# A change to a kernel

A Trainium2 kernel in raw Bass. Each change is traced through the code before it is run; then its result is given, and at the end why.

## The inputs

From the reference program:

~~~python
D_MODEL = 1024
BATCH = 1
SEQ = 512
DEPTH = 1
HEAD_DIM = 64
ATT_SLOTS = 8
DIL_PATTERNS = ((128, 1), (512, 4), (2048, 16))
N_DIL = 3
ATT_SUBHEADS = ATT_SLOTS * N_DIL
ATT_BLOCK = 128
ATT_Q = ATT_SUBHEADS * HEAD_DIM
ATT_KV = ATT_SLOTS * HEAD_DIM
ALIBI_MAX_EXP = 8.0
CONV_CH = 512
CONV_K = 31
MLSTM_HEADS = 4
MLSTM_DH = 128
MLSTM_W = MLSTM_HEADS * MLSTM_DH
MLSTM_CONV_K = 4
MLSTM_CHUNK = 128
N_BRANCH = 3
N_GROUPS_MOE = 4
EXPERTS_PER_GROUP = 8
N_EXPERTS = N_GROUPS_MOE * EXPERTS_PER_GROUP
TOP_K = 2
D_EXPERT = 256
MOE_BLOCK = 128
PLE_DIM = 256
EPS = 1e-6
SPLITS = (ATT_Q, ATT_KV, ATT_KV, 2 * CONV_CH, MLSTM_W, MLSTM_W, MLSTM_W, MLSTM_W,
          MLSTM_HEADS, MLSTM_HEADS, N_BRANCH * D_MODEL)
D_IN = sum(SPLITS)
SPLIT_IDX = tuple(int(c) for c in np.cumsum(SPLITS)[:-1])
kernel_name = "hybrid_dilated_conv_mlstm_hmoe"
~~~

The reference program's inputs, by name, type and shape:

~~~text
x: float32 [1, 512, 1024]
p: float32 [1, 1, 512, 256]
g_mix: float32 [1, 1024]
w_in: float32 [1, 1024, 8712]
conv_w: float32 [1, 31, 512]
conv_b: float32 [1, 512]
conv_ln_g: float32 [1, 512]
conv_ln_b: float32 [1, 512]
mlstm_conv_w: float32 [1, 4, 1024]
mlstm_conv_b: float32 [1, 1024]
mlstm_i_bias: float32 [1, 4]
mlstm_f_bias: float32 [1, 4]
w_br_att: float32 [1, 512, 1024]
w_br_conv: float32 [1, 512, 1024]
w_br_mlstm: float32 [1, 512, 1024]
w_out: float32 [1, 1024, 1024]
g_ffn: float32 [1, 1024]
w_router_g: float32 [1, 1024, 4]
b_router_g: float32 [1, 4]
w_router_e: float32 [1, 1024, 32]
b_router_e: float32 [1, 32]
w_exp_gate: float32 [1, 32, 1024, 256]
w_exp_up: float32 [1, 32, 1024, 256]
w_exp_down: float32 [1, 32, 256, 1024]
g_ple: float32 [1, 1024]
w_ple_gate: float32 [1, 1024, 1024]
w_ple_proj: float32 [1, 256, 1024]
g_final: float32 [1024]
~~~

## The kernel

This version passes the check below. Parts that the changes do not touch are left out, as marked.

~~~python
from contextlib import ExitStack
import numpy as np
import concourse.bass as bass
from concourse import mybir
F32 = mybir.dt.float32
F32R = mybir.dt.float32r
I32 = mybir.dt.int32
ALU = mybir.AluOpType
ACT = mybir.ActivationFunctionType
AXX = mybir.AxisListType.X
P = 128
D = 1024
SEQ = 512
T = SEQ // P
# ... lines 15 to 22 left out
MCONV_K = 4
DH = 128
NGROUP, PER_GROUP = 4, 8
NEXP = NGROUP * PER_GROUP
HID = 256
PLE = 256
EPS = 1e-6
# ... lines 30 to 35 left out
NBLK = 48
OVER = NBLK - NEXP
# ... lines 38 to 40 left out
ROWS = 4
# ... lines 42 to 52 left out
G_MIX, G_FFN, G_PLE, CONV_W, CONV_B, LN_G, LN_B, MCONV, EPS_COL, IF_BIAS, NCHAN = (
    0, 8, 16, 24, 148, 152, 156, 160, 200, 201, 202)
def constants():
# ... lines 56 to 59 left out
    row, col = np.arange(P)[:, None], np.arange(P)[None, :]
    put("ident", row == col)
    put("upper", row < col)
    put("ones", 1.0)
    put("mean", 1.0 / CH)
    put("causal", np.where(row > col, BIG, 0.0))
# ... lines 66 to 74 left out
    put("iota48", np.arange(NBLK)[None])
# ... lines 76 to 82 left out
    put("ids", (2 * ids - 2 * OUT_OF_RANGE).reshape(P, 4 * T))
    put("slot64", np.arange(P)[None] % BLK)
    put("nowhere", 2 * OUT_OF_RANGE + (row >= BLK))
# ... lines 86 to 92 stand in the diff
    with ExitStack() as ctx:
        offset_of = {}
        def sb(name, shape, dt=F32):
            offset_of[name] = -(-nc.sbuf_base // 32) * 32
            return ctx.enter_context(nc.sbuf_tensor(name, shape, dt))
        def sem(name):
            return ctx.enter_context(nc.semaphore(name))
        x_sb = sb("x_sb", [P, T, D])
        hT = sb("hT", [P, KD, SEQ])
        mT = sb("mT", [P, KD, SEQ])
        cst = sb("cst", [P, NCONST])
        chn = sb("chn", [P, NCHAN])
        yT = sb("yT", [P, 3, ROUNDS, SEQ])
        arena = sb("arena", [P, 128 * 256])
        def parts_in(name, tensor, shape, skip=0):
            return nc.alloc_sbuf_tensor_at(name, shape, F32R, offset=offset_of[tensor] + 4 * skip)
        x_parts = parts_in("x_parts", "x_sb", [P, T * D])
# ... lines 110 to 114 left out
        r_b = sb("r_b", [P, 36])
        small = sb("small", [P, 96])
# ... lines 117 to 181 left out
        ple_rows = [Place(at, memory).take(D) for at, memory in ((16, yflat), (20, yflat), (16, arena), (20, arena))]
        x_flat = x_sb[:, :, :].rearrange("p t d -> p (t d)")
        hT_flat = hT[:, :, :].rearrange("p k s -> p (k s)")
        up_w = [Place(16).take(4096), yflat[:, 0:4096]] + [Place(at).take(4096) for at in (48, 88, 0, 64)] + [hT_flat]
        down_w = [Place(32).take(2048), yflat[:, 4096:6144]] + [Place(at).take(2048) for at in (40, 112, 104)]\
            + [x_flat[:, 0:2 * D], x_flat[:, 2 * D:4 * D]]
# ... lines 188 to 194 left out
        work = cst[:, 5 * P:5 * P + 1792]
        xT = [work[:, b * 512:(b + 1) * 512].rearrange("p (k h s) -> p k h s", k=KD // 2, h=2) for b in range(2)]
        h_high, h_low = mT_parts, hT_parts
        wtm_high = x_parts[:, 0:3 * D].rearrange("p (k c) -> p k c", k=KD)
        w_if_high = x_parts[:, 0:KD * 36].rearrange("p (k c) -> p k c", k=KD)
        w_if_low_parts = Place(16, low_parts).take(KD, 36)
        cm_high = [cm_high_b, x_parts[:, 3 * D:4 * D]]
        gate_high = [x_parts[:, br * D:(br + 1) * D] for br in range(3)]
# ... lines 203 to 207 left out
        wb_high = [x_parts[:, 3 * D:3 * D + 512], x_parts[:, 3 * D + 512:4 * D], Place(30, y_parts).take(4 * P)]
        hx = [work[:, 1024 + b * P:1024 + (b + 1) * P].rearrange("p (j s) -> p j s", j=2) for b in range(2)]
        sgx = [work[:, 1280 + b * P:1280 + (b + 1) * P] for b in range(2)]
        hs = [work[:, 1536 + b * P:1536 + (b + 1) * P] for b in range(2)]
# ... lines 212 to 218 stand in the diff
        merged_low = parts_in("merged_low", "arena", [P, KD, SEQ])
        merged_high = mT_parts
        sg6 = Place(76).take(2, D)
        pl = Place(96)
        yk01, yk23 = pl.take(2, 2, D), Place(56).take(2, 2, D)
        yk = [yk01[:, 0], yk01[:, 1], yk23[:, 0], yk23[:, 1]]
        gfin_sb = Place(84).take(D)
        turn_banks = ((PA, PB), (S_1, S_4), (S_16, TR), (OUT, MM))
# ... lines 227 to 233 stand in the diff
        wr_sb = sb("wr_sb", [P, KD, 36])
        rl = sb("rl", [P, T, 36])
        le = sb("le", [P, T, NEXP])
        oh = sb("oh", [P, 2, T, NEXP])
        tmp = sb("tmp", [P, 8, NEXP])
        oh4 = sb("oh4", [P, T, NGROUP])
        k_swapped = nc.alloc_sbuf_tensor_at("k_swapped", [P, SEQ], F32, offset=offset_of["le"])
        t4 = sb("t4", [P, T, NGROUP])
        cc = sb("cc", [P, T + 1, NEXP])
        rank_terms = sb("rank_terms", [P, 2, 2, NEXP])
        best = sb("best", [P, T, 8])
        best_at = sb("best_at", [P, 8], mybir.dt.uint32)
        best_index = sb("best_index", [P, 8])
        ov = sb("ov", [P, 3, NEXP])
        per = sb("per", [P, 12, 2, T])
# ... lines 249 to 270 stand in the diff
        den = small[:, 40:48]
        rden = small[:, 48:56]
        ucol = sb("ucol", [P, T, 4])
        ecol = sb("ecol", [P, T, 4])
        square_halves, mean_halves = small[:, 58:62], small[:, 62:66]
        first_square, first_mean = small[:, 56:57], small[:, 57:58]
        slope_now = sb("slope_now", [P, 6])
        md = sb("md", [P, 2, T])
# ... lines 279 to 299 left out
        x2_spilled = sem("x2_spilled")
# ... lines 301 to 358 left out
        merge_step = sem("merge_step")
        merged = sem("merged")
        wo_loaded = sem("wo_loaded")
# ... lines 362 to 373 stand in the diff
        table_ready = sem("table_ready")
        pw_loaded = sem("pw_loaded")
        ple_mm = sem("ple_mm")
# ... lines 377 to 384 left out
        gate_sig = sem("gate_sig")
# ... lines 386 to 390 left out
        y_scaled = sem("y_scaled")
# ... lines 392 to 419 left out
        takes_wait = sb("takes_wait", [1, 4])
        block = ctx.enter_context(nc.Block())
        @block.sync
        def _(sp):
            sp.dma_start(chn[:, :], chan).then_inc(chan_loaded, 16)
            for t in range(T):
                sp.dma_start(x_sb[:, t, :], x[t * P:(t + 1) * P, :]).then_inc(x_loaded[t], 16)
# ... lines 427 to 456 left out
            def gate_weights(slot, dt):
                sp.dma_start(wg[slot], w_gate[dt, :, :, :]).then_inc(mw_loaded[slot], 16)
            def branch_weights(slot, dt):
                sp.dma_start(wb[slot], w_branch[dt, :, :, :]).then_inc(bw_loaded[slot], 16)
# ... lines 461 to 471 left out
            def up_weights_in_halves(n):
                for half in range(2):
                    part = slice(half * 2048, (half + 1) * 2048)
# ... lines 475 to 483 left out
            for t in range(T):
                if t == T - 1:
                    sp.wait_ge(branch_done, 3 * KD - 1)
                sp.dma_start(x_sb[:, t, :], x[t * P:(t + 1) * P, :]).then_inc(x_loaded[t], 16)
# ... lines 488 to 494 left out
            sp.wait_ge(x2_mm, T)
            up_weights(2)
            up_weights(3)
# ... lines 498 to 509 stand in the diff
                    sp.wait_ge(x2_turned, T + 2)
                    down_weights(5)
# ... lines 512 to 518 stand in the diff
            sp.wait_ge(x2_spilled, T * 16)
            sp.wait_ge(x2_turned, 2 * T + 1)
            down_weights(6)
# ... lines 522 to 528 stand in the diff
                    sp.wait_ge(up_done, 1)
                    up_weights(n)
                if n + 1 < NEXP:
                    sp.wait_ge(up_done, n + 2 - RING)
# ... lines 533 to 536 left out
            def x2_row_back(t):
                sp.dma_start(x_sb[:, t, :], x2_rows[t * P:(t + 1) * P, :]).then_inc(rows_loaded[t], 16)
# ... lines 539 to 553 left out
            with sp.If(n_over > 0):
                with sp.Fori(0, MAX_OVER) as j:
                    with sp.If(j < n_over):
                        sp.wait_ge(down_done, NEXP + j)
                        e = sp.value_load(ctl[0:1, bass.ds(j + 1, 1)], min_val=0, max_val=NEXP - 1)
# ... lines 559 to 565 left out
            for t in range(T):
                for cols in (slice(0, D),) if t < T - 1 else (slice(0, 512), slice(512, D)):
                    sp.wait_ge(out_ready, t + 1 + (cols.start > 0))
                    sp.dma_start(out[t * P:(t + 1) * P, cols], x_sb[:, t, cols]).then_inc(stored, 16)
            sp.wait_ge(stored, (T + 1) * 16)
        @block.scalar
        def _(act):
            roots = [0]
            def root(dst, total, squared, count):
                roots[0] += 1
                act.wait_ge(squared, count)
                act.activation(dst, total, ACT.Sqrt, scale=1.0 / D, bias=chn[:, EPS_COL:EPS_COL + 1]).then_inc(rooted, 1)
# ... lines 578 to 580 left out
            for t in range(T):
# ... lines 582 to 584 left out
                act.activation(junk1, x_sb[:, t, :], ACT.Square, accum_out=ss[:, t:t + 1]).then_inc(x_squared, 1)
# ... lines 586 to 588 left out
            def round_cm(r, n):
                act.wait_ge(cm_loaded[n % 4], (2 * r + n // 4 + 1) * 16)
                act.wait_ge(cm_done, CM_CREDIT + r * CM_ORDER + n - 1)
                act.activation(cm_high[n % 2], wcm[:, n % 4, :], ACT.Copy).then_inc(rounded, 1)
            def round_gate(s, br):
                act.activation(gate_high[br], wg[s][:, br, :], ACT.Copy).then_inc(rounded, 1)
            def h_rounding(t):
                for half in range(2):
                    act.wait_ge(x_turned, 2 * t + half + 1)
                    act.activation(h_high[:, 4 * half:4 * half + 4, t * P:(t + 1) * P],
                                   turn_banks[t][half][:, :].rearrange("p (k s) -> p k s", k=4), ACT.Copy).then_inc(h_rounded, 1)
# ... lines 600 to 604 left out
            act.activation(w_if_high, w_if_low, ACT.Copy).then_inc(w_if_rounded, 1)
# ... lines 606 to 609 left out
            def forget_gate():
# ... lines 611 to 615 left out
                act.activation(forget_log[0:4, :], forget_log[0:4, :], ACT.Exp, scale=-1.0).then_inc(act_step, 1)
                act.wait_ge(act_step, 3)
                act.activation(forget_log[0:4, :], forget_log[0:4, :], ACT.Ln, bias=1.0).then_inc(act_step, 1)
            def bound_exponent():
                act.wait_ge(prefix_ready, 7)
                act.activation(rows[0:4, 4, :], rows[0:4, 3, :], ACT.Exp, scale=-1.0).then_inc(act_step, 1)
            def tile_out(r, n):
                act.wait_ge(cm_done, CM_CREDIT + r * CM_ORDER + n + 1)
                dst, scale = {0: (raw[:, 0, MCONV_K - 1:], 1.0), 1: (raw[:, 1, MCONV_K - 1:], 1.0),
# ... lines 625 to 629 left out
                act.activation(dst, (PA, PB)[n % 2][:, :], ACT.Copy, scale=scale).then_inc(bank_read[n % 2], 1)
            def gate_out(r):
                act.wait_ge(cm_done, CM_CREDIT + r * CM_ORDER + 3)
                act.activation(sgt, PA[:, :], ACT.Copy).then_inc(bank_read[0], 1)
            def open_gate(r):
                act.wait_ge(bank_read[0], FREE + 6 * r + 2)
                act.activation(sgt, sgt, ACT.Sigmoid).then_inc(gate_open, 1)
            def round_tm(r):
                act.wait_ge(tm_loaded, (r + 1) * 16)
                act.activation(wtm_high, wtm, ACT.Copy).then_inc(rounded, 1)
            def probs_copy(r, u):
                n = (u % 4 + 1) * P
                act.wait_ge(probs_turned, r * 8 + u + 1)
                act.activation(pT_sb[:, u % 2, 0:n], TR[:, 0:n], ACT.Copy).then_inc(pt_ready, 1)
            def outputs_copy(r, branch):
                if branch == MEMORY:
                    act.wait_ge(ym_turned, r + 1)
                    act.activation(yT[:, 0, r, :], MM[:, :], ACT.Copy).then_inc(y_ready, 1)
                else:
                    act.wait_ge(att_turned, r + 1)
                    act.activation(yT[:, 1, r, :], TR[:, :], ACT.Copy).then_inc(y_ready, 1)
            def projections(r):
# ... lines 652 to 654 left out
                for c in range(2):
                    act.wait_ge(mconv_step, r * MCONV_STEPS + 4 * (c + 1))
                    act.activation(sqk[:, c], qk[:, c], ACT.Sigmoid).then_inc(mq_sig, 1)
# ... lines 658 to 671 left out
            def memory_weights(r, j):
                at, width = M_AT[j], (T - j) * P
                act.wait_ge(mbd_ready, r + 1)
                act.activation(wm[:, at:at + P], mbd[:, j * P:(j + 1) * P], ACT.Exp,
                               bias=ucol[:, j, r:r + 1], scale=-1.0).then_inc(m_weights, 1)
                if j < T - 1:
                    act.activation(wm[:, at + P:at + width], mb[:, r, (j + 1) * P:], ACT.Exp,
                                   bias=ucol[:, j, r:r + 1], scale=-1.0).then_inc(m_weights, 1)
            def token_out(r, u):
                act.wait_ge(tm_done, r * T + u + 1)
                act.activation(tmv[:, u, 0:3 * P], (PA, PB)[u % 2][:, 0:3 * P], ACT.Copy).then_inc(bank_read[u % 2], 1)
            def out_gate():
                act.activation(sgo, tmv[:, :, P:2 * P], ACT.Sigmoid).then_inc(sgo_ready, 1)
# ... lines 685 to 704 left out
            def round_branch(dt, br):
                if dt:
                    act.wait_ge(branch_done, 3 * (dt - 1) + br + 1)
                act.activation(wb_high[br], wb[dt % 2][:, br, :], ACT.Copy).then_inc(branch_rounded, 1)
            def last_units(r):
                token_out(r, 0)
                for u in range(8):
# ... lines 712 to 720 left out
                    if u == 6:
# ... lines 722 to 724 left out
                        act.activation(lnr, lnr, ACT.Exp, scale=-0.5).then_inc(ln_root, 1)
                    if u == 7:
                        out_gate()
                    if u == 5:
                        act.wait_ge(y_ready, FREE + 2 * r)
                        act.activation(y_high[0][:, 0:r, :], yT[:, 0, 0:r, :], ACT.Copy).then_inc(y_rounded, 1)
# ... lines 731 to 741 left out
                act.activation(y_high[1][:, 0:r, :], yT[:, 1, 0:r, :], ACT.Copy).then_inc(y_rounded, 1)
# ... lines 743 to 750 left out
                act.activation(y_high[0][:, r, :], yT[:, 0, r, :], ACT.Copy).then_inc(y_rounded, 1)
# ... lines 752 to 755 left out
                act.activation(y_high[1][:, r, :], yT[:, 1, r, :], ACT.Copy).then_inc(y_rounded, 1)
# ... lines 757 to 774 left out
            def conv_rounded(c):
                act.wait_ge(yconv_ready, c + 1)
                act.activation(y_high[2][:, c, :], yT[:, 2, c, :], ACT.Copy).then_inc(y_rounded, 1)
            def wo_rounding(half, first, end):
                for k in range(first, end):
                    act.activation(wo_high[half][:, k, :], wo[:, half, k, :], ACT.Copy).then_inc(rounded, 1)
            def merged_rounding(dt):
                act.wait_ge(merged, FREE + dt + 1)
                act.activation(merged_high[:, dt, :], merged_T[:, dt, :], ACT.Copy).then_inc(rounded, 1)
            for dt in range(KD):
                for br in range(3):
# ... lines 786 to 791 left out
                    act.activation(sgm[:, br], (PA, PB, S_16)[br][:, :], ACT.Sigmoid).then_inc(gate_read, 1)
# ... lines 793 to 812 left out
            for i in range(2 * T):
                t, total = i % T, (square_halves, ss2)[i // T]
                act.wait_ge(x2_ready, i + 1 + (i == 2 * T - 1))
                if i:
                    act.wait_ge(x2_squared, i)
                act.activation(junk2, x_sb[:, t, i // T * 512:(i // T + 1) * 512], ACT.Square,
                               accum_out=total[:, t:t + 1]).then_inc(x2_squared, 1)
                if i >= T:
                    act.wait_ge(x2_squared, i + 1)
# ... lines 822 to 838 stand in the diff
            def scale_rows(n, b2, slot, scattered):
# ... lines 840 to 846 stand in the diff
                if k % 4 == 0:
                    act.wait_ge(pg_loaded[b], 16)
                act.activation(pg_high[b][:, part], pg_w[b][:, part], ACT.Copy,
                               scale=chn[:, G_PLE + k:G_PLE + k + 1]).then_inc(rounded, 1)
# ... lines 851 to 863 left out
            def ple_out(t):
                act.wait_ge(ple_mm, 2 * t + 1)
                act.activation(ple_rows[t][:, 0:512], PA[:, :], ACT.Copy).then_inc(ple_copied[0], 1)
# ... lines 867 to 878 left out
            def h3_rounding(t):
                for half in range(2):
                    act.wait_ge(x3_turned, 2 * t + half + 1)
                    act.activation(h_high[:, 4 * half:4 * half + 4, t * P:(t + 1) * P],
                                   (S_16, OUT)[half][:, :].rearrange("p (k s) -> p k s", k=4), ACT.Copy).then_inc(h_rounded, 1)
            for t in range(T):
# ... lines 885 to 889 left out
                act.activation(junk3, x_sb[:, t, :], ACT.Square, accum_out=ss3[:, t:t + 1]).then_inc(x3_squared, 1)
            root(rr3, ss3, x3_squared, T)
            act.wait_ge(x3_rstd, 1)
            for t in range(T):
                if 1 <= t < T - 1:
                    h3_rounding(t + 1)
                for half in range(2):
# ... lines 897 to 899 left out
                    act.activation(sg6[:, t % 2, half * 512:(half + 1) * 512],
                                   (PA, PB, S_1, S_4)[(2 * t + half) % 4][:, :],
                                   ACT.Sigmoid, scale=rr3[:, t:t + 1]).then_inc(pg_sig, 1)
                    if t == T - 1 and half == 0:
                        act.wait_ge(x4_ready, T)
                        act.activation(sg6[:, 0, 0:512], x_sb[:, t, 0:512], ACT.Square, accum_out=first_square).then_inc(x4_squared, 1)
                if t < T - 1:
                    act.wait_ge(x4_ready, t + 1)
                    act.activation(sg6[:, t % 2], x_sb[:, t, :], ACT.Square, accum_out=ss4[:, t:t + 1]).then_inc(x4_squared, 1)
# ... lines 909 to 912 left out
            act.activation(sg6[:, 0, 512:D], x_sb[:, T - 1, 512:D], ACT.Square, accum_out=ss4[:, T - 1:T]).then_inc(x4_squared, 1)
            act.wait_ge(x4_squared, T + 1)
            act.wait_ge(x3_rstd, 2)
            act.activation(rr4[:, T - 1:T], ss4[:, T - 1:T], ACT.Sqrt, scale=1.0 / D, bias=first_mean).then_inc(rooted, 1)
        @block.tensor
        def _(pe):
# ... lines 919 to 1206 left out
            def by_slot(bank, at, slots, entries, a, first, end):
                for side in range(2):
                    last = mm(bank[side * BLK:(side + 1) * BLK, at], slots[:, a, :], entries, first, end)
                return last
            for q in range(2):
                mm(LAST_RANKS, ones, tmp[:, q, :].unsqueeze(1).to_broadcast([P, 2, NEXP]), q == 0, False)
            pe.wait_ge(picked, 3)
            mm(LAST_RANKS[:, NEXP:], ones, tmp[:, 2, :], False, False)
            def hits(first, end, starts, stops):
                for k in range(2):
                    for t in range(first, end):
                        a = k * T + t
                        last = by_slot(HIT, slice(0, 2 * NEXP), slot_of, entries_ids[:, a, :, :], a,
                                       starts and k + t == 0, stops and k == 1 and t == T - 1)
                return last
            pe.wait_ge(slots_ready, 1)
# ... lines 1223 to 1225 left out
            pe.wait_ge(slots_ready, 2)
            hits(2, T, False, True).then_inc(routing_mm, 1)
            for q in range(T):
                last = mm(TOTALS, ones, tmp[:, q, :], q == 0, q == T - 1)
            last.then_inc(routing_mm, 1)
            for q in range(5):
# ... lines 1232 to 1243 stand in the diff
                if not first:
                    pe.wait_ge(xT_ready, n)
                for k in range(KD // 2):
                    last = pe.transpose(TR[:, k * P:(k + 1) * P], xr[slot][:, k * P:(k + 1) * P], ident)
                last.then_inc(rows_turned, 1)
            def up(n, b2, w, gu_free, between=None):
                pe.wait_ge(xT_ready, n + 1)
                gu_free()
                for k in range(KD):
                    if k == KD // 2 and between:
                        between()
                    for side in range(2):
                        last = mm(GU[b2][side * BLK:(side + 1) * BLK, 0:2 * P], xT[b2][:, k % 4, k // 4, :],
                                  w[:, k * 512 + side * 2 * P:k * 512 + (side + 1) * 2 * P], k == 0, k == KD - 1)
                last.then_inc(up_done, 1)
            def turn_hidden(n, b2):
                pe.wait_ge(h_swished, n + 1)
                pe.transpose(HT[:, 0:P], hs[b2], ident).then_inc(h_turned, 1)
            def down(n, b2, w, y_free):
                pe.wait_ge(hx_ready, n + 1)
                y_free()
                for j in range(2):
                    for side in range(2):
                        at = j * 1024 + side * 512
                        last = mm(Y[b2][side * BLK:(side + 1) * BLK, :], hx[b2][:, j, :], w[:, at:at + 512], j == 0, j == 1)
# ... lines 1269 to 1272 left out
            def expert_down(n):
                if n == RING:
                    pe.wait_ge(early_loaded, 32)
                down(n, n % 2, down_of(n), nothing if n < 2 else lambda: pe.wait_ge(y_scaled, n - 1))
            for n in range(NEXP):
# ... lines 1278 to 1280 left out
                if n + 1 < NEXP:
                    slot = (n + 1) % ROWS
# ... lines 1283 to 1303 left out
            with pe.If(n_over > 0):
                with pe.Fori(0, MAX_OVER) as j:
                    with pe.If(j < n_over):
# ... lines 1307 to 1310 left out
                        down(NEXP + j, 0, down_w[3], lambda: pe.wait_ge(y_scaled, NEXP + j))
            pe.wait_ge(y_scaled, NEXP)
# ... lines 1313 to 1343 left out
        def _(dve):
            steps = [0]
            def chain(ins):
                steps[0] += 1
                ins.then_inc(dve_step, 1)
                dve.wait_ge(dve_step, steps[0])
# ... lines 1350 to 1363 left out
            def rstd(root, total, done=None, offset=EPS):
                rooted_seen[0] += 1
                dve.wait_ge(rooted, rooted_seen[0])
                steps[0] += 1
                dve.tensor_scalar(total, total, 1.0 / D, offset, ALU.mult, ALU.add).then_inc(dve_step, 1)
                chain(dve.reciprocal(root, root))
                if root.shape[-1] == 1:
                    chain(dve.scalar_tensor_tensor(total, total, root, root, ALU.mult, ALU.mult))
                else:
                    chain(dve.tensor_tensor(total, total, root, ALU.mult))
                    chain(dve.tensor_tensor(total, total, root, ALU.mult))
                chain(dve.tensor_scalar(total, total, -0.5, 1.5, ALU.mult, ALU.add))
                last = dve.tensor_tensor(root, root, total, ALU.mult)
                if done:
                    last.then_inc(done[0], 1)
                    dve.wait_ge(*done)
                else:
                    chain(last)
# ... lines 1382 to 1652 left out
            def add_x2(i):
# ... lines 1654 to 1658 left out
                for first, end in pieces:
                    part = x_sb[:, t, half * 512 + first:half * 512 + end]
                    dve.tensor_tensor(part, part, (PA, PB, S_1, S_4)[i % 4][:, first:end], ALU.add).then_inc(x2_ready, 1)
            def h2_half(i):
# ... lines 1663 to 1666 left out
                for n, (first, end) in enumerate(pieces):
                    dve.wait_ge(x2_turned, i + n + 1)
                    dve.tensor_tensor(h2_piece[i % 2][:, first:end, :],
                                      (S_16, OUT)[(i + n) % 2][:, 0:(end - first) * P].rearrange("p (k s) -> p k s", k=end - first),
# ... lines 1671 to 1677 stand in the diff
                chain(dve.tensor_reduce(top, value, AXX, ALU.max))
                chain(dve.scalar_tensor_tensor(scratch, value, top, rev, ALU.is_equal, ALU.mult))
                chain(dve.tensor_reduce(at, scratch, AXX, ALU.max))
            numbers = const("iota48")[:, 0:NEXP]
            slots = const("slot64")[:, 0:BLK]
            slot_rows = slot_of.rearrange("p (k t) j -> p k t j", k=2)
            def ranked(first, counts, ready):
                tiles = slice(first, first + 2)
                dve.wait_ge(routing_mm, ready)
                chain(dve.tensor_tensor(rank_terms[:, :, :, :], counts.rearrange("p (t e) -> p t e", e=NEXP).unsqueeze(1)
                                        .to_broadcast([P, 2, 2, NEXP]), oh[:, :, tiles, :], ALU.mult))
                chain(dve.tensor_reduce(per[:, 7, :, tiles], rank_terms[:, :, :, :], AXX, ALU.add))
                dve.tensor_tensor(slot_rows[:, :, tiles], per[:, 7, :, tiles].unsqueeze(3).to_broadcast([P, 2, 2, BLK]),
                                  slots.unsqueeze(1).unsqueeze(1).to_broadcast([P, 2, 2, BLK]), ALU.is_equal).then_inc(slots_ready, 1)
            def pick(t, meanwhile):
                of = lambda q: per[:, q, 0, t:t + 1]
                groups, experts, left = rl[:, t, 0:NGROUP], rl[:, t, NGROUP:], le[:, t, :]
                dve.wait_ge(logits_done, T + t + 1)
                chain(dve.scalar_tensor_tensor(rl[:, t, :], logits_in(t, 1), rr2[:, t:t + 1], r_b[:, :], ALU.mult, ALU.add))
                if t < T - 1:
                    chain(dve.scalar_tensor_tensor(rl[:, t, :], logits_in(t, 0), rr2[:, t:t + 1], rl[:, t, :], ALU.mult, ALU.add))
# ... lines 1699 to 1703 left out
                chain(dve.scalar_tensor_tensor(left.rearrange("p (g e) -> p g e", g=NGROUP),
                                               spread(oh4[:, t, :], [P, NGROUP, PER_GROUP], 2), BIG,
# ... lines 1706 to 1727 left out
            dve.wait_ge(x2_squared, T)
            dve.tensor_scalar(mean_halves, square_halves, 1.0 / D, EPS, ALU.mult, ALU.add).then_inc(mean_ready, 1)
# ... lines 1730 to 1736 left out
            oh8 = oh[:, :, :, :].rearrange("p k t e -> p (k t) e")
            flat = lambda q: per[:, q, :, :].rearrange("p k t -> p (k t)")
            p_g = per[:, 2, 0, :]
            rank, over_of, beyond = (flat(q) for q in (7, 9, 10))
# ... lines 1741 to 1744 left out
            dve.tensor_tensor(per[:, 0, 1, :].unsqueeze(2), best[:, :, 1:2], best[:, :, 0:1], ALU.subtract).then_inc(picked, 1)
            ranked(2, LAST_RANKS, 2)
            dve.wait_ge(routing_mm, 3)
            dve.tensor_scalar(table[:, :, 0:NEXP], HIT[:, 0:2 * NEXP].rearrange("p (w e) -> p w e", w=2), const("nowhere"),
                              None, ALU.add).then_inc(table_ready, 1)
# ... lines 1750 to 1752 left out
            chain(dve.tensor_tensor(over, spread(cc[:, T, :], [P, NEXP, 7], 2), spread(const("limit"), [P, NEXP, 7], 1),
# ... lines 1754 to 1759 left out
            chain(dve.reciprocal(p_g, p_g))
            dve.wait_ge(act_step, 7)
            chain(dve.tensor_scalar(per[:, 5, 0, :], per[:, 0, 0, :], 1.0, None, ALU.add))
# ... lines 1763 to 1776 stand in the diff
                chain(dve.tensor_scalar(beyond, beyond, 1.0, None, ALU.min))
                chain(dve.tensor_tensor(over_of, over_of, beyond, ALU.mult))
                chain(dve.tensor_scalar(over_of, over_of, 1.0, None, ALU.subtract))
                chain(dve.tensor_tensor(over_column, spread(over_of, [P, 8, OVER], 2),
                                        spread(const("iota48")[:, 0:OVER], [P, 8, OVER], 1), ALU.is_equal))
# ... lines 1782 to 1787 stand in the diff
                                        const("iota48", 1)[:, 0:MAX_OVER].unsqueeze(2).to_broadcast([1, MAX_OVER, NEXP]), ALU.is_le))
                chain(dve.tensor_reduce(ctlf[:, 1:1 + MAX_OVER], over1, AXX, ALU.add))
                chain(dve.tensor_scalar(ctlf[:, 1:1 + MAX_OVER], ctlf[:, 1:1 + MAX_OVER], NEXP - 1.0, None, ALU.min))
                chain(dve.tensor_copy(ctlf[:, 0:1], ov[0:1, 1, NEXP - 1:NEXP]))
                dve.tensor_tensor(over_slot, spread(rank, [P, 8, BLK], 2), spread(slots, [P, 8, BLK], 1),
                                  ALU.is_equal).then_inc(slots_ready, 1)
            def over_rows():
# ... lines 1795 to 1801 stand in the diff
                dve.tensor_tensor(xT[b2], TR[:, :].rearrange("p (k h s) -> p k h s", k=KD // 2, h=2),
                                  chn[:, G_FFN:G_FFN + KD].rearrange("p (h k) -> p k h", h=2).unsqueeze(3)
                                  .to_broadcast([P, KD // 2, 2, BLK]),
                                  ALU.mult).then_inc(xT_ready, 1)
            def swiglu(n, b2):
                dve.wait_ge(gate_sig, n + 1)
                dve.tensor_tensor(sgx[b2], GU[b2][:, 0:P], sgx[b2], ALU.mult).then_inc(gate_mul, 1)
                dve.wait_ge(gate_mul, n + 1)
                dve.tensor_tensor(hs[b2], GU[b2][:, P:2 * P], sgx[b2], ALU.mult).then_inc(h_swished, 1)
# ... lines 1811 to 1824 left out
            def pg_remainder(k):
                b, part = k // 4, slice(k % 4 * D, (k % 4 + 1) * D)
# ... lines 1827 to 1829 left out
            def ple_second_half(t):
                dve.wait_ge(ple_mm, 2 * t + 2)
                dve.tensor_copy(ple_rows[t][:, 512:D], PB[:, :]).then_inc(ple_copied[1], 1)
# ... lines 1833 to 1847 left out
            for t in range(T):
                dve.wait_ge(rows_loaded[t], 48)
                chain(dve.tensor_tensor(x_sb[:, t, :], x_sb[:, t, :], yk[t][:, 0, :], ALU.add))
                dve.tensor_tensor(x_sb[:, t, :], x_sb[:, t, :], yk[t][:, 1, :], ALU.add).then_inc(x3_ready, 1)
# ... lines 1852 to 1859 left out
            for t in range(T):
                if 1 <= t < T - 1:
                    h3_remainder(t + 1)
                for half in range(2):
# ... lines 1864 to 1868 left out
                    if t == T - 1:
                        dve.tensor_tensor(x_sb[:, t, cols], x_sb[:, t, cols], ple_rows[t][:, cols], ALU.add).then_inc(x4_ready, 1)
                    if t == T - 1 and half == 0:
                        dve.wait_ge(x4_squared, T)
                        dve.tensor_scalar(first_mean, first_square, 1.0 / D, EPS, ALU.mult, ALU.add).then_inc(x3_rstd, 1)
                        dve.wait_ge(x3_rstd, 2)
                if t < T - 1:
                    dve.tensor_tensor(x_sb[:, t, :], x_sb[:, t, :], ple_rows[t], ALU.add).then_inc(x4_ready, 1)
# ... lines 1877 to 1883 left out
        def _(pool):
# ... lines 1885 to 1887 left out
            for r in range(ROUNDS):
# ... lines 1889 to 1898 left out
                pool.tensor_tensor(mbd.rearrange("p (t s) -> p t s", t=T),
                                   mb[:, r:r + 1, :].rearrange("p a (t s) -> p (a t) s", t=T),
                                   const("causal").unsqueeze(1).to_broadcast([P, T, P]), ALU.add).then_inc(mbd_ready, 1)
                for u in range(8):
# ... lines 1903 to 1907 left out
                        pool.wait_ge(probs_turned, r * 8 + u - 1)
                    pool.tensor_tensor(dst[:, 0:n], sc[:, u % 2, 0:n], sc[:, u % 2, n:2 * n], ALU.add).then_inc(pool_step, 1)
                    pool.wait_ge(pool_step, r * 8 + u + 1)
# ... lines 1911 to 1921 stand in the diff
                pool.indirect_dma_start(out=expert_halves,
                                        out_offset=bass.IndirectOffsetOnAxis(ap=row_halves, axis=0),
                                        in_=yr[slot], in_offset=None, bounds_check=4 * SEQ - 1,
# ... lines 1925 to 1927 left out
            for n in range(NEXP):
                slot = n % ROWS
                if n + ROWS < NEXP:
                    pool.wait_ge(rows_turned, n + 1)
                    gather_rows(slot, table[:, 0, n + ROWS:n + ROWS + 1], rows_gathered[slot])
                pool.wait_ge(y_scaled, n + 1)
                scatter_rows(slot, table[:, 1, n:n + 1], rows_scattered[slot])
# ... lines 1935 to 1939 left out
            with pool.If(n_over > 0):
                with pool.Fori(0, MAX_OVER) as j:
                    with pool.If(j < n_over):
                        take_wait(0)
                        pool.tensor_copy(gidx[:, 0, :], table[:, 0, bass.ds(NEXP + j, 1)]).then_inc(idx_copied, 1)
# ... lines 1945 to 1947 left out
                        pool.wait_ge(y_scaled, NEXP + 1 + j)
                        take_wait(0)
                        pool.tensor_copy(sidx[:, 0, :], table[:, 1, bass.ds(NEXP + j, 1)]).then_inc(idx_copied, 1)
# ... lines 1951 to 1955 left out
def layout(a):
# ... lines 1957 to 1971 left out
    per = lambda v: v.reshape(-1, P).T
# ... lines 1973 to 2021 left out
~~~

## The check

Each version is built for the chip and then run in the instruction-level simulator with its race detector on. The run must end, and the outputs must be finite and agree with the reference within bounds. A version can fail by a data race, a semaphore race, a deadlock, NaN or inf, wrong values, a read of memory that it has not written, or a refusal by the build. The simulator fills memory that was never written with NaN and refuses most reads of bytes that still belong to an earlier tile.

## Change 1, to the kernel above

~~~diff
--- before.py
+++ after.py
@@ -86,7 +86,6 @@
     return c
 def build(nc, x, consts, chan, g_mix, r_bias, g_final, w_cm, w_tm, w_if, w_gate, w_branch, w_out,
           w_router, w_expert, w_pg, w_pp, pT, out):
-    normed = nc.dram_tensor("normed", [SEQ, D], F32, kind="Internal").ap()
     expert_rows = nc.dram_tensor("expert_rows", [2 * SEQ, D], F32, kind="Internal").ap()
     x2_rows = nc.dram_tensor("x2_rows", [SEQ, D], F32, kind="Internal").ap()
     bound_rows = nc.dram_tensor("bound_rows", [4 * SEQ], F32, kind="Internal").ap()
@@ -212,7 +211,6 @@
         pple_w = hT_flat[:, 0:2 * D].rearrange("p (k d) -> p k d", k=2)
         p_in = hT_flat[:, 2 * D:2 * D + 2 * SEQ].rearrange("p (k s) -> p k s", k=2)
         junk1, junk2, junk3 = bias_flat[:, 0:D], Place(80).take(512), Place(72).take(D)
-        n2 = work[:, 0:D]
         h2_piece = [Place(82).take(4, P), work[:, 1024:1536].rearrange("p (k s) -> p k s", k=4)]
         wo_high = [parts_in(f"wo_high{half}", "arena", [P, KD, 512], at * 256)[:, :, :] for half, at in enumerate((48, 64))]
         wo_low = parts_in("wo_low", "arena", [P, 2, KD, 512], 88 * 256)
@@ -227,7 +225,7 @@
         mflat = mT[:, :, :].rearrange("p k s -> p (k s)")
         xr = [mflat[:, b * 512:(b + 1) * 512] for b in range(ROWS)]
         yr = [mflat[:, (ROWS + b) * 512:(ROWS + b + 1) * 512] for b in range(ROWS)]
-        normed_halves = normed.rearrange("s (h c) -> (s h) c", h=2)
+        x2_halves = x2_rows.rearrange("s (h c) -> (s h) c", h=2)
         expert_halves = expert_rows.rearrange("s (h c) -> (s h) c", h=2)
         GU, HT, Y, HIT, HIT_WEIGHT, OVER_HIT = (MM, S_1), S_4, (OUT, S_16), PA, S_16, PB
         RANKS, LAST_RANKS, TOTALS = PA[:, 0:2 * NEXP], S_4[:, 0:2 * NEXP], MM[:, 64:64 + NEXP]
@@ -249,22 +247,23 @@
         ctl = sb("ctl", [1, 16], I32)
         ctlf = sb("ctlf", [1, 16])
         table = sb("table", [P, 2, NBLK], I32)
-        table_weight = sb("table_weight", [P, NBLK])
+        table_weight = sb("table_weight", [P, 2, NBLK])
+        root_square = sb("root_square", [P, T])
         gidx = sb("gidx", [P, 1, 1], I32)
         sidx = sb("sidx", [P, 1, 1], I32)
         entries_ids = Place(84).take(512).rearrange("p (a w e) -> p a w e", a=2 * T, w=2)
-        entries_weight = mflat[:, 2048:2304].rearrange("p (a e) -> p a e", a=2 * T)
+        entries_weight = mflat[:, 2048:2560].rearrange("p (a w e) -> p a w e", a=2 * T, w=2)
         slot_of = Place(86).take(512).rearrange("p (a j) -> p a j", a=2 * T)
         over_cmp = mflat[:, 2816:3040].rearrange("p (e m) -> p e m", m=7)
         over_slot = mflat[:, 3072:3584].rearrange("p (a j) -> p a j", a=2 * T)
-        over_entries = mflat[:, 3584:3968].rearrange("p (a w b) -> p a w b", a=2 * T, w=3)
-        over_column = mflat[:, 3968:4096].rearrange("p (a b) -> p a b", a=2 * T)
+        over_entries = mflat[:, 3584:4096].rearrange("p (a w b) -> p a w b", a=2 * T, w=4)
+        over_column = mflat[:, 2816:2944].rearrange("p (a b) -> p a b", a=2 * T)
         over_ids = mflat[0:1, 3072:3072 + MAX_OVER * NEXP].rearrange("p (b e) -> p b e", e=NEXP)
         def logits_in(t, half):
             at = 256 + (2 * t + half) * 36 - 128
             return TR[:, at:at + 36] if t < T - 1 else MM[:, 0:36]
-        def table_w(col):
-            return table_weight[:, col:col + 1] if isinstance(col, int) else table_weight[:, bass.ds(col, 1)]
+        def table_w(q, col):
+            return table_weight[:, q, col:col + 1] if isinstance(col, int) else table_weight[:, q, bass.ds(col, 1)]
         ss, rr, ss2, rr2, ss3, rr3, ss4, rr4 = (small[:, 4 * i:4 * i + 4] for i in range(8))
         mx3 = small[:, 32:38].rearrange("p (b g) -> p b g", b=2)
         nmx = small[:, 38:40]
@@ -362,12 +361,9 @@
         x2_mm = sem("x2_mm")
         x2_ready = sem("x2_ready")
         x2_squared = sem("x2_squared")
-        n2_ready = sem("n2_ready")
-        n2_stored = sem("n2_stored")
         x2_turned = sem("x2_turned")
         h2_ready = sem("h2_ready")
         mean_ready = sem("mean_ready")
-        root_ready = sem("root_ready")
         logits_done = sem("logits_done")
         routed = sem("routed")
         slots_ready = sem("slots_ready")
@@ -498,12 +494,8 @@
             def store_x2(t):
                 sp.wait_ge(x2_ready, T + t + 1 + (t == T - 1))
                 sp.dma_start(x2_rows[t * P:(t + 1) * P, :], x_sb[:, t, :]).then_inc(x2_spilled, 16)
-            def store_n2(t):
-                sp.wait_ge(n2_ready, t + 1)
-                sp.dma_start(normed[t * P:(t + 1) * P, :], n2).then_inc(n2_stored, 16)
             for t in range(T - 1):
                 store_x2(t)
-                store_n2(t)
                 if t == 1:
                     sp.wait_ge(x2_spilled, 2 * 16)
                     sp.wait_ge(x2_squared, T + 2)
@@ -512,7 +504,6 @@
             sp.wait_ge(x2_mm, 2 * T)
             down_weights(3)
             store_x2(T - 1)
-            store_n2(T - 1)
             down_weights(4)
             up_weights_in_halves(4)
             up_weights_in_halves(5)
@@ -522,7 +513,6 @@
             sp.wait_ge(logits_done, 2 * T)
             sp.wait_ge(routing_mm, 5)
             sp.wait_ge(x2_squared, 2 * T)
-            sp.wait_ge(n2_stored, T * 16)
             down_weights(RING + 1)
             for n in range(RING, NEXP):
                 if n == RING:
@@ -822,17 +812,13 @@
                     act.wait_ge(mean_ready, 1)
                     act.activation(rr2[:, t:t + 1], ss2[:, t:t + 1], ACT.Sqrt, scale=1.0 / D,
                                    bias=mean_halves[:, t:t + 1]).then_inc(rooted, 1)
-                    act.wait_ge(root_ready, t + 1)
-                    if t:
-                        act.wait_ge(n2_stored, t * 16)
-                    act.activation(n2, x_sb[:, t, :], ACT.Copy, scale=rr2[:, t:t + 1]).then_inc(n2_ready, 1)
             act.wait_ge(picked, T)
             act.activation(t4[:, :, :], t4[:, :, :], ACT.Exp).then_inc(act_step, 1)
             act.wait_ge(picked, T + 2)
             act.activation(per[:, 0, 0, :], per[:, 0, 1, :], ACT.Exp).then_inc(act_step, 1)
             def gate_sigmoid(n, b2):
                 act.wait_ge(up_done, n + 1)
-                act.activation(sgx[b2], GU[b2][:, 0:P], ACT.Sigmoid).then_inc(gate_sig, 1)
+                act.activation(sgx[b2], GU[b2][:, 0:P], ACT.Sigmoid, scale=table_w(1, n)).then_inc(gate_sig, 1)
             def hidden_copy(n, b2):
                 act.wait_ge(h_turned, n + 1)
                 act.activation(hx[b2], HT[:, 0:P].rearrange("p (j s) -> p j s", j=2), ACT.Copy).then_inc(hx_ready, 1)
@@ -840,7 +826,7 @@
                 act.wait_ge(down_done, n + 1)
                 if scattered is not None:
                     act.wait_ge(rows_scattered[slot], scattered)
-                act.activation(yr[slot], Y[b2][:, :], ACT.Copy, scale=table_w(n)).then_inc(y_scaled, 1)
+                act.activation(yr[slot], Y[b2][:, :], ACT.Copy, scale=table_w(0, n)).then_inc(y_scaled, 1)
             act.wait_ge(table_ready, 2)
             def round_pg(k):
                 b, part = k // 4, slice(k % 4 * D, (k % 4 + 1) * D)
@@ -1232,12 +1218,12 @@
                 mm(Y[0][:, :], ident, cst[:, 0:512])
             pe.wait_ge(slots_ready, 3)
             for a in range(2 * T):
-                last = by_slot(HIT_WEIGHT, slice(0, NEXP), slot_of, entries_weight[:, a, :], a, a == 0, a == 2 * T - 1)
+                last = by_slot(HIT_WEIGHT, slice(0, 2 * NEXP), slot_of, entries_weight[:, a, :, :], a, a == 0, a == 2 * T - 1)
             last.then_inc(routing_mm, 1)
             def over_table():
                 pe.wait_ge(slots_ready, 4)
                 for a in range(2 * T):
-                    last = by_slot(OVER_HIT, slice(0, 3 * OVER), over_slot, over_entries[:, a, :, :], a, a == 0, a == 2 * T - 1)
+                    last = by_slot(OVER_HIT, slice(0, 4 * OVER), over_slot, over_entries[:, a, :, :], a, a == 0, a == 2 * T - 1)
                 last.then_inc(routing_mm, 1)
             def turn_block(n, slot, gathered, value, first=False):
                 pe.wait_ge(gathered, value)
@@ -1671,7 +1657,7 @@
                                       chn[:, G_FFN + 4 * half + first:G_FFN + 4 * half + end].unsqueeze(2).to_broadcast([P, end - first, P]),
                                       ALU.mult).then_inc(h2_ready, 1)
             def row_root(t):
-                rstd(rr2[:, t:t + 1], ss2[:, t:t + 1], (root_ready, t + 1), offset=mean_halves[:, t:t + 1])
+                rstd(rr2[:, t:t + 1], ss2[:, t:t + 1], offset=mean_halves[:, t:t + 1])
             def spread(ap, shape, axis):
                 return ap.unsqueeze(axis).to_broadcast(shape)
             def first_max(value, rev, scratch, top, at):
@@ -1763,14 +1749,19 @@
             chain(dve.reciprocal(per[:, 5, 0, :], per[:, 5, 0, :]))
             chain(dve.tensor_tensor(per[:, 6, 0, :], p_g, per[:, 5, 0, :], ALU.mult))
             chain(dve.tensor_tensor(per[:, 6, 1, :], per[:, 6, 0, :], per[:, 0, 0, :], ALU.mult))
-            dve.tensor_tensor(entries_weight, oh8, spread(flat(6), [P, 8, NEXP], 2), ALU.mult).then_inc(slots_ready, 1)
+            chain(dve.tensor_tensor(root_square[:, :], rr2, rr2, ALU.mult))
+            chain(dve.tensor_tensor(per[:, 6, :, :], per[:, 6, :, :], spread(root_square[:, :], [P, 2, T], 1), ALU.mult))
+            roots = rr2.unsqueeze(1).unsqueeze(3)
+            dve.tensor_tensor(entries_weight.rearrange("p (k t) w e -> p k t w e", k=2)[:, :, :, 1], oh[:, :, :, :],
+                              roots.to_broadcast([P, 2, T, NEXP]), ALU.mult)
+            dve.tensor_tensor(entries_weight[:, :, 0, :], oh8, spread(flat(6), [P, 8, NEXP], 2), ALU.mult).then_inc(slots_ready, 1)
             chain(dve.tensor_tensor(tmp[:, :, :], oh8, spread(ov[:, 2, :], [P, 8, NEXP], 1), ALU.mult))
             chain(dve.tensor_reduce(over_of, tmp[:, :, :], AXX, ALU.add))
             past = over_cmp[:, 0:8, :]
             chain(dve.tensor_tensor(past, spread(rank, [P, 8, 7], 2), spread(const("limit"), [P, 8, 7], 1), ALU.is_ge))
             chain(dve.tensor_reduce(beyond, past, AXX, ALU.add))
             dve.wait_ge(routing_mm, 5)
-            dve.tensor_copy(table_weight[:, 0:NEXP], HIT_WEIGHT[:, 0:NEXP]).then_inc(table_ready, 1)
+            dve.tensor_copy(table_weight[:, :, 0:NEXP], HIT_WEIGHT[:, 0:2 * NEXP].rearrange("p (w e) -> p w e", w=2)).then_inc(table_ready, 1)
             def over_slots():
                 chain(dve.scalar_tensor_tensor(rank, beyond, -float(BLK), rank, ALU.mult, ALU.add))
                 chain(dve.tensor_tensor(over_of, over_of, beyond, ALU.add))
@@ -1782,6 +1773,8 @@
                 dve.tensor_tensor(over_entries[:, :, 0:2, :], over_column.unsqueeze(2).to_broadcast([P, 8, 2, OVER]),
                                   ids.unsqueeze(3).to_broadcast([P, 8, 2, OVER]), ALU.mult)
                 dve.tensor_tensor(over_entries[:, :, 2, :], over_column, spread(flat(6), [P, 8, OVER], 2), ALU.mult)
+                dve.tensor_tensor(over_entries.rearrange("p (k t) w b -> p k t w b", k=2)[:, :, :, 3],
+                                  over_column.rearrange("p (k t) b -> p k t b", k=2), roots.to_broadcast([P, 2, T, OVER]), ALU.mult)
             def over_experts():
                 over1 = over_ids[:, :, :]
                 chain(dve.tensor_tensor(over1, ov[0:1, 1, :].unsqueeze(1).to_broadcast([1, MAX_OVER, NEXP]),
@@ -1795,7 +1788,7 @@
                 dve.wait_ge(routing_mm, 6)
                 dve.tensor_scalar(table[:, :, NEXP:NBLK], OVER_HIT[:, 0:2 * OVER].rearrange("p (w b) -> p w b", w=2),
                                   const("nowhere"), None, ALU.add)
-                dve.tensor_copy(table_weight[:, NEXP:NBLK], OVER_HIT[:, 2 * OVER:3 * OVER])
+                dve.tensor_copy(table_weight[:, :, NEXP:NBLK], OVER_HIT[:, 2 * OVER:4 * OVER].rearrange("p (w b) -> p w b", w=2))
                 dve.tensor_copy(ctl[:, :], ctlf[:, :]).then_inc(routed, 1)
             def turned_block(n, b2):
                 dve.wait_ge(rows_turned, n + 1)
@@ -1911,11 +1904,11 @@
                     pool.tensor_tensor(dst[:, n - near:n], dst[:, n - near:n], sc[:, u % 2, 2 * n:2 * n + near],
                                        ALU.add).then_inc(probs_ready, 1)
             pool.wait_ge(table_ready, 1)
-            pool.wait_ge(n2_stored, T * 16)
+            pool.wait_ge(x2_spilled, T * 16)
             def take_wait(cell):
                 pool.tensor_tensor(takes_wait[:, cell:cell + 1], ones[0:1, 0:1], ones[0:1, 0:1], ALU.add)
             def gather_rows(slot, token_halves, done):
-                pool.indirect_dma_start(out=xr[slot], out_offset=None, in_=normed_halves,
+                pool.indirect_dma_start(out=xr[slot], out_offset=None, in_=x2_halves,
                                         in_offset=bass.IndirectOffsetOnAxis(ap=token_halves, axis=0),
                                         bounds_check=2 * SEQ - 1, oob_is_err=False).then_inc(done, 16)
             def scatter_rows(slot, row_halves, done):
~~~

### Trace

1. Hunks in order.
- DRAM `normed` goes, and so does `n2 = work[:, 0:D]`.
- `normed_halves` becomes `x2_halves` over `x2_rows`.
- `table_weight` grows to [P,2,48], and `root_square` [P,4] is new.
- `entries_weight` becomes mflat 2048:2560, `over_entries` 3584:4096 with w=4, and `over_column` 2816:2944. `table_w` takes q.
- `n2_ready`, `n2_stored` and `root_ready` go.
- sync: `store_n2` goes in all its calls, with its waits, and so does the `n2_stored` wait before `down_weights(RING + 1)`.
- scalar: the n2 Copy goes. The sigmoid gets `scale=table_w(1, n)` and `scale_rows` gets `table_w(0, n)`.
- tensor: HIT_WEIGHT (S_16) takes 64 columns and OVER_HIT (PB) takes 64.
- vector: `row_root` chains; root squares, second weight plane, fourth over plane and two-plane copies are added.
- pool: waits for `x2_spilled` 64 and gathers from `x2_halves`.

2. Algebra. With r the row root, the old value is silu(r·g)·(r·u) = r²·g·u·sigmoid(r·g). The new code has sigmoid(scale r · GU gate), then a product with the raw gate and the raw up, then down (linear), then a scale of weight·r². `per[:, 6]` is multiplied by `root_square`, and plane 1 carries r itself. The gamma in `turned_block` is per channel and stays. The values agree.

3. Shapes. `entries_weight` is 8·2·32 = 512 columns and `over_entries` is 8·4·16 = 512, ending at 4096. `over_column` is 8·16 = 128. `rr2.unsqueeze(1).unsqueeze(3)` is [P,1,4,1], broadcast to [P,2,4,32] or [P,2,4,16]. The outputs `[:, :, :, 1]` and `[:, :, :, 3]` leave [P,2,4,n], which is three free dims, as in `rank_terms`. Both PSUM writes are 64 fp32 columns, 256 bytes of one bank. HIT_WEIGHT is read back through a (w e) view matching the entry order. These are legal.

4. Is `rr2` complete when `root_square` reads it? `row_root` passes no `done`, so `rstd` runs `chain(last)`, which waits for its own increment. The per[:,6] product is chained before plane 0 reads `flat(6)`. The plane 1 write has no increment, but the plane 0 write after it increments `slots_ready`. The Trainium skill's description of the PSUM engines says VectorE queues are strict FIFO, and plane 1 is issued first on that queue. The PE waits `slots_ready` 3. No fault is shown there.

5. Aliases in mflat. `over_cmp` (2816:3040) is last read by the chained reduce into `beyond`, and `over_column` is written later in `over_slots` after more chained steps. `over_ids` and `over_slot` start at 3072. yr[0] is 2048:2560, and ACT writes it only after `table_ready` 2, which follows `routing_mm` 5, so the PE has read `entries_weight`. yr[1] is 2560:3072 and now holds `over_column`. ACT writes it for n=1 only after `down_done` 2, hence after `swiglu(1)` on DVE. The call place of `over_slots` is left out, so this cannot be closed fully. `over_slot` already lives in yr[2], one expert later.

6. Empty slots. Ids out of range are skipped by the gather, so the old `merged_high` values remain, which are finite. r is 0 there, so sigmoid gives 0.5, and the output scale is 0. No NaN arises.

7. `table_w(1, n)`: ACT waits `table_ready` 2 before the experts. `over_rows` writes columns 32..47 of both planes (offsets 32..47 and 80..95) while ACT reads offset n or 48+n, n<32. These are disjoint. For the overflow blocks a `bass.ds` column is used. The `routed` wait on ACT is in left-out lines.

8. DRAM. `store_x2(t)` waits `x2_ready` T+t+1, plus 1 for the last: 5, 6, 7, 9. Four DMAs of 16 give 64 and the pool waits for exactly 64, the full count. Every row of `x2_rows` is therefore written before the first gather. `work` 0:1024 now has only xT as user in this phase.

9. Removed waits, one by one. `store_n2(t)` made the sync queue wait `n2_ready` t+1. On ACT the copy for t came after `wait_ge(x2_squared, i + 1)` with i = T+t. So `store_n2(1)` implied squares 1..6, and `store_n2(3)` implied all eight. What did these protect in x_sb?
- Trip t=1: `down_weights(5)` overwrites x_flat 0:2D (tiles 0 and 1). The printed waits are `x2_spilled` 32, `x2_squared` T+2 = 6 and `x2_turned` T+2. Square i=5 reads tile 1, so count 6 covers it. This one is closed.
- Last: `down_weights(6)` overwrites x_flat 2D:4D (tiles 2 and 3).

10. Sync before `down_weights(6)` now waits `x2_mm` 8, `x2_ready` 9, `x2_spilled` 64 and `x2_turned` 9. The square at i=7 is `act.activation(junk2, x_sb[:, 3, 512:1024], ACT.Square, ...)`, started after `x2_ready` 9 and counted as `x2_squared` 8. The sync queue's only wait for `x2_squared` 2T stands after `down_weights(6)`, before `down_weights(RING + 1)`. Old code: `store_n2(T - 1)` held the queue for `n2_ready` 4, after square 8. New code: that hold is gone.

11. Could another wait imply it? `x2_spilled` 64 needs `x2_ready`, DMA completion and the waits ahead of its stores on the sync queue, among them `x2_squared` 6 but not 8. `x2_turned` 9 comes from PE transposes of x_sb, which need the added values. Piece 9 shares its bank with turn 7, whose release is DVE's `h2_ready`; `h2_half` as printed waits for turns, not squares. The explicit `x2_squared` wait beside `x2_turned` for `down_weights(5)` fits turns not implying squares. The body of `up_weights_in_halves`, some PE lines and the DVE interleaving are left out. No printed line orders square 7 before the weight DMA. In time the spill needs about 2 µs after `x2_ready` 9 and the square of 512 elements well under 1 µs, so values would normally be right, but the read and the write are unordered.

12. The `n2_stored` wait before `down_weights(RING + 1)` guarded n2 and its store. `x2_squared` 8 still stands there for `junk2`. Space grows by about 224 bytes; the total cannot be formed from printed lines.

13. Weighing: arithmetic, shapes, weights and gather order hold. The fault met first is `down_weights(6)` writing tiles 2 and 3 of x_sb with no order against ACT's last square, an order formerly carried by `store_n2(T - 1)`. A data race report is the forecast, with doubt because left-out waits may still order the pair.

Verdict before the run: it fails with a data race (chance of passing: 40 in 100).

### Result

The version failed with a data race.

~~~text
RaceCondition: Single-core race (core 0)
WRITE(x_sb) without proper synchronization with prior op READ(x_sb) which is Activation instruction #351, but this WRITE is only synchronized with Activation instructions through #350. The current op is SDMA packets on HWDGE queue of SP (qSPDynamicHW) engines 0,1,2,3,4,5,6,7,8,9,10,11,12,13,14,15 (#90 on engine 0).
Prior Instruction I-1135 : ACT Activation wait:S[x2_squared]>=7 out=[dt.float32@arena_set+20480:[[32768, 128], [1, 512]], dt.float32@small_set+11:[[96, 128], [1, 1]]] in=[dt.float32@x_sb_set+3584:[[4096, 128], [1, 512]], 0, 1, 0] func=ActivationFunctionType.Square  update:S[x2_squared]++1
Current Instruction I-220 :  SP DMACopy wait:S[x2_turned]>=9 out=[dt.float32@x_sb_set+2048:[[4096, 128], [1, 2048]]] in=[dt.float32@in_w_expert_set+4722688:[[6144, 128], [1, 2048]]] queue=qSPDynamicHW mode=Copy oob_is_err=True cce_op=AluOpType.bypass single_packet=False ant_dge_precooked=True  update:S[we_loaded6]+=16
~~~

## Trying a fix

Steps 10 and 11 found it: I-1135 (Activation #351) is square i = 7, reading x_sb at 3584, and I-220 is `down_weights(6)` writing from 2048 behind `x2_turned` 9, synchronized only through #350. The repair must supply `x2_squared` 2T before that DMA.

~~~diff
--- before.py
+++ after.py
@@ -510,4 +510,5 @@
             sp.wait_ge(x2_spilled, T * 16)
             sp.wait_ge(x2_turned, 2 * T + 1)
+            sp.wait_ge(x2_squared, 2 * T)
             down_weights(6)
             sp.wait_ge(logits_done, 2 * T)
~~~

Count 8 of `x2_squared` comes only after square i = 7, so the weight write follows its read. The old queue waited here for the last `n2_ready`, which came later still on ACT, so a deadlock is unlikely. The main doubt is a hidden fault: `over_column` now lies in yr[1], and the call place of `over_slots` is left out. The existing layout of `over_slot` in yr[2] makes that risk moderate. Chance of passing: 83 in 100.

The patched version passed the check.

The run confirms that waiting for square 8 orders the pair; the patched version was not run on a chip. This cures the fault. It gives up only the earlier issue of `down_weights(6)`, and the later `x2_squared` wait is now redundant. "The old queue waited here" is inexact: the `n2_ready` 4 wait stood in `store_n2(T - 1)`, before `down_weights(4)`. The pass shows no fault from the doubted `over_column` alias, whose call place is left out.

## Why change 1 failed

By the Trainium skill's overview, engines run in parallel and are ordered through semaphores, so a DMA on the sync queue that is to overwrite bytes after Scalar has read them must wait for a count that is ordered after that read. Before the change the last `n2_ready` wait, passed on down the sync queue, supplied it. A chip could put weights into the sum of squares of tile 3; the spill's completion latency makes that unlikely in time, but nothing forbids it.

The trace in hindsight. Steps 9 and 10 decided it: the waits lost with `store_n2(T - 1)` were listed, and square 8 was found unordered against `down_weights(6)`.

Step 6 is false as worded for later trips: "the old `merged_high` values remain" holds for a row of a ring slot only until a gather first fills that row. From n = 4 an empty row may hold a row gathered earlier; that is finite too.

Step 12 says that the `n2_stored` wait before `down_weights(RING + 1)` guarded n2. That is not supported: n2 lay in `work`, a part of `cst`, and none of the printed weight buffers lies there. The destination of that DMA is not printed.

Step 11 rested partly on left-out lines. The result settles that none of them orders the last square. Step 5 left open where `over_slots` is called, and step 4 relied on Vector queue order for the write without an increment. The patched version keeps both and the check accepted them.

To carry over. When a store is removed from an issuing queue, list every event its wait implied through the producing engine, and test each later DMA on that queue that overwrites bytes those events read, or that touches bytes they wrote. A wait on the same semaphore placed after that DMA does not help it.
